# A change to a kernel

A Trainium2 kernel in raw Bass for eight cores. Each change is traced through the code before it is run; then its result is given, and at the end why.

## The inputs

From the reference program:

~~~python
D_MODEL = 1024
BATCH = 2
SEQ = 8192
DEPTH = 4
N_MIXERS = 3
N_META = 16
RMS_EPS = 1e-6
N_HEADS = 16
N_KV_HEADS = 4
HEAD_DIM = 64
GROUP = N_HEADS // N_KV_HEADS
WINDOW = 128
BLOCK = 128
N_BUCKETS = 32
MAX_DISTANCE = 128
CONV_WIDTH = 3
POOL_WINDOWS = (2, 4, 8, 16)
N_POOL_GROUPS = len(POOL_WINDOWS)
POOL_GROUP_DIM = D_MODEL // N_POOL_GROUPS
D_FF = ((8 * D_MODEL + 3 * 256 - 1) // (3 * 256)) * 256
N_ATTN = len(range(0, DEPTH, N_MIXERS))
N_CONV = len(range(1, DEPTH, N_MIXERS))
N_POOL = len(range(2, DEPTH, N_MIXERS))
kernel_name = "hybrid_swa_sink_shortconv_pool_decoder"
def setup_inputs(seed: int = 0) -> dict:
    key = jax.random.key(seed)
    ks = jax.random.split(key, 20)
    f32 = jnp.float32
    qkv_out = (N_HEADS + 2 * N_KV_HEADS) * HEAD_DIM
    nrm = lambda k, shape, s: jax.random.normal(k, shape, f32) * s
    return {
        "x": nrm(ks[0], (BATCH, SEQ, D_MODEL), 1.0),
        "meta_tokens": nrm(ks[1], (N_META, D_MODEL), 1.0),
        "rel_bias_table": nrm(ks[2], (N_BUCKETS, N_HEADS), 0.5),
        "norm_mix": 1.0 + nrm(ks[3], (DEPTH, D_MODEL), 0.02),
        "norm_ffn": 1.0 + nrm(ks[4], (DEPTH, D_MODEL), 0.02),
        "norm_final": 1.0 + nrm(ks[5], (D_MODEL,), 0.02),
        "attn_w_qkv": nrm(ks[6], (N_ATTN, D_MODEL, qkv_out), D_MODEL ** -0.5),
        "attn_b_qkv": nrm(ks[7], (N_ATTN, qkv_out), 0.02),
        "attn_w_o": nrm(ks[8], (N_ATTN, N_HEADS * HEAD_DIM, D_MODEL), (N_HEADS * HEAD_DIM) ** -0.5),
        "attn_b_o": nrm(ks[9], (N_ATTN, D_MODEL), 0.02),
        "attn_sinks": nrm(ks[10], (N_ATTN, N_HEADS), 1.0),
        "conv_w_in": nrm(ks[11], (N_CONV, D_MODEL, 3 * D_MODEL), D_MODEL ** -0.5),
        "conv_w": nrm(ks[12], (N_CONV, CONV_WIDTH, D_MODEL), CONV_WIDTH ** -0.5),
        "conv_w_out": nrm(ks[13], (N_CONV, D_MODEL, D_MODEL), D_MODEL ** -0.5),
        "pool_w": nrm(ks[14], (N_POOL, N_POOL_GROUPS, POOL_GROUP_DIM, POOL_GROUP_DIM), POOL_GROUP_DIM ** -0.5),
        "pool_scale": 1.0 + nrm(ks[15], (N_POOL, D_MODEL), 0.1),
        "ffn_w_gate": nrm(ks[16], (DEPTH, D_MODEL, D_FF), D_MODEL ** -0.5),
        "ffn_w_up": nrm(ks[17], (DEPTH, D_MODEL, D_FF), D_MODEL ** -0.5),
        "ffn_w_down": nrm(ks[18], (DEPTH, D_FF, D_MODEL), D_FF ** -0.5),
    }
~~~

## The kernel

This version passes the check below. Parts that the changes do not touch are left out, as marked.

~~~python
import os
import numpy as np
import concourse.bass as bass
import concourse.mybir as mybir
from concourse.bass_utils import run_bass_kernel_spmd
F32 = mybir.dt.float32
BF16 = mybir.dt.bfloat16
AF = mybir.ActivationFunctionType
ALU = mybir.AluOpType
D = 1024
KC = 8
DFF = 2816
FC = 22
NMETA = 16
# ... lines 15 to 21 left out
RING_ELEMS = 2048
NSLOT = 6
class _Rec:
    def __getattr__(self, name):
        def f(*a, **kw):
            return (name, a, kw)
        return f
_I = _Rec()
# ... lines 30 to 34 left out
class Prog:
# ... lines 36 to 46 left out
    def op(self, eng, fn, reads=(), writes=(), inc=True, dma=None):
# ... lines 48 to 63 left out
        for d in (raw, war):
            for k, v in d.items():
                if k == eng and (eng == "pe" or dma is not None):
                    continue
                if seen.get(k, 0) < v:
                    seen[k] = v
                    waits.append((k, v))
# ... lines 71 to 86 left out
        self.q[eng].append((waits, fn, incinfo))
        return tok
    def alias(self, old_bufs, new_bufs):
        toks = []
        for o in old_bufs:
            if o.lw is not None:
                toks.append(o.lw)
            toks.extend(o.rd)
        for n in new_bufs:
            n.rd.extend(toks)
    def emit(self, nc, final_waits):
        sems = {}
        for k in list(self.cnt.keys()):
            sems[k] = nc.alloc_semaphore("s_" + str(k).replace(" ", "").replace("'", "").replace("(", "").replace(")", "").replace(",", "_"))
        qmap = {"pe": "tensor", "act": "scalar", "dve": "vector", "pool": "gpsimd", "sp": "sync"}
        with nc.Block() as block:
            for eng in self.ENGS:
                lst = self.q[eng]
                fw = final_waits if eng == "sp" else ()
# ... lines 106 to 133 left out
LEFT = 144
XT = LEFT + 144 + CHUNK
NLAYER = 4
NPASS = 3
PASS = (
    dict(c0=0, n=800, tiles=((0, 416), (416, 384)), b0=-3, hb=(-2, 10)),
    dict(c0=800, n=640, tiles=((0, 320), (320, 320)), b0=4, hb=(10, 20)),
    dict(c0=1440, n=768, tiles=((0, 384), (384, 384)), b0=9, hb=(20, 32)),
)
NT = 800
LAST_TILES0 = ((160, 320), (480, 320))
NVS = 8
# ... lines 146 to 148 left out
def _keys(c0, c1, g=32):
    return range(c0 // g, (c1 - 1) // g + 1)
def _hbcol(p, j):
# ... lines 152 to 159 stand in the diff
    for cost, step in main:
        step()
        done += cost
        while i < n and (i + 1) * total <= done * n * 1.0001:
            side[i]()
            i += 1
    while i < n:
        side[i]()
        i += 1
def build():
    nc = bass.Bass("TRN2", target_bir_lowering=False)
    P = Prog()
    B = P.buf
    def din(name, shape):
        return nc.dram_tensor(name, list(shape), F32, kind="ExternalInput").ap()
    x_d = din("x", [128, KC, XT])
# ... lines 176 to 187 left out
    eb_d = din("bias_band", [128, 2 * 4 * 512])
    ebf_d = din("bias_first", [128, 4 * 256])
# ... lines 190 to 197 left out
    def sb(name, shape, dt=F32):
        return nc.alloc_sbuf_tensor("sb_" + name, list(shape), dt)
    h = sb("h", [128, KC, HCOLS])
    abm_raw = sb("abm", [128, KC * NT], BF16)
    abm = abm_raw[:].rearrange("p (k t) -> p k t", k=KC)
    abf = sb("abf", [128, KC, NT], BF16)
    qt_raw = sb("qt", [128, KC * NT], BF16)
    qt = qt_raw[:].rearrange("p (k t) -> p k t", k=KC)
    gbf_raw = sb("gbf", [128, 8 * NT], BF16)
    gbf = gbf_raw[:].rearrange("p (k t) -> p k t", k=8)
    abl = gbf_raw[:, 0:KC * 160].rearrange("p (k t) -> p k t", k=KC)
# ... lines 209 to 213 left out
    ring = sb("ring", [128, NSLOT, RING_ELEMS], BF16)
# ... lines 215 to 219 left out
    eb = sb("eb", [128, 2 * 4 * 512])
    ebm = sb("ebm", [64, 256])
# ... lines 222 to 233 left out
    ebf = scr[:, 0:1024]
    xl = scr[:, 1024:1024 + KC * LEFT].rearrange("p (k t) -> p k t", k=KC)
# ... lines 236 to 239 left out
    NPT = 4
# ... lines 241 to 244 left out
    yf = [r[:, 0:KC * 384 * 2].bitcast(F32).rearrange("p (k w) -> p k w", k=KC) for r in (abm_raw, qt_raw)]
    ps = [nc.alloc_psum_tensor("ps%d" % i, [128, 512], F32) for i in range(8)]
    psb = [B("ps", i) for i in range(8)]
    def gcol(kind, l):
        i = {"mix": l, "ffn": 4 + l, "fin": 8}[kind]
        return gam[:, i * KC:(i + 1) * KC]
    def hk(k, c0, c1):
        return [B("h", k, i) for i in _keys(c0, c1)]
    def tk(name, k, c0, c1):
        return [B(name, k, i) for i in _keys(c0, c1)]
    def tall(name, c0=0, c1=NT):
        return [B(name, k, i) for k in range(KC) for i in _keys(c0, c1)]
# ... lines 257 to 263 left out
    def nxt(name, pool=(0, 1)):
        i = rot.get(name, 0)
        rot[name] = i + 1
        return pool[i % len(pool)]
    def sload(dst, src, sem, *keys):
        bs = [B(*k) for k in keys]
        P.op("sp", _I.dma_start(out=dst, in_=src), writes=bs, dma=sem)
        return bs
    claim("scr", [B("ebf"), B("xl")])
    sload(gam[:], gam_d, "s0", ("gam",))
# ... lines 274 to 285 stand in the diff
    for r in (SINK_ROW, 64 + SINK_ROW):
# ... lines 287 to 301 stand in the diff
    P.op("dve", _I.memset(kt[:], 0.0), writes=[b for pr in range(2) for b in ktk(pr, 0, KTC)])
    P.op("dve", _I.memset(va[:, 0, :], 0.0), writes=[B("va", 0)])
    P.op("dve", _I.memset(vbe[:], 0.0), writes=[B("vbe", s) for s in range(NVS)])
    P.op("dve", _I.memset(vbo[:], 0.0), writes=[B("vbo", s) for s in range(NVS)])
    P.op("dve", _I.memset(zcar[:], 0.0), writes=[B("zcar", c) for c in range(KC)])
    P.op("dve", _I.memset(acar[:], 0.0), writes=[B("acar", c) for c in range(KC)])
# ... lines 308 to 315 stand in the diff
        st = {}
        def square(k):
# ... lines 318 to 345 left out
        steps = [lambda k=k: square(k) for k in range(KC + 1)] + [root]
        if dst is not None:
            steps += [lambda k=k: scale(k) for k in range(KC)]
        return steps, st
    def h_tile(p, t):
# ... lines 351 to 367 stand in the diff
        steps = []
        for t in out_tiles(l, p):
            src, keys = h_tile(p, t)
            steps += norm_steps(src, keys, t[1], gcol("ffn", l), lambda k, t=t: abf[:, k, t[0]:t[0] + t[1]],
                                lambda k, t=t: tk("abf", k, t[0], t[0] + t[1]))[0]
        return steps
    def h_add(p, t, m, bank, scalar_ap=None, mult=False, rd=()):
        c0 = PASS[p]["c0"] + t[0]
        n = t[1]
        dst = h[:, m, c0:c0 + n]
        keys = hk(m, c0, c0 + n)
        if scalar_ap is None:
            P.op("dve", _I.tensor_tensor(out=dst, in0=ps[bank][:, 0:n], in1=dst, op=ALU.add),
                 reads=[psb[bank]] + keys, writes=keys)
        else:
            P.op("dve", _I.scalar_tensor_tensor(out=dst, in0=ps[bank][:, 0:n], scalar=scalar_ap, in1=dst,
                                                op0=(ALU.mult if mult else ALU.add), op1=ALU.add),
                 reads=[psb[bank]] + keys + list(rd), writes=keys)
    MAIN6 = (0, 1, 2, 3, 4, 5)
# ... lines 387 to 392 stand in the diff
                                 rhs=src[:, k, t[0]:t[0] + t[1]], start=(k == 0), stop=(k == nk - 1)),
                 reads=[B("ring", s)] + tk(sname, k, t[0], t[0] + t[1]), writes=[psb[bank]], inc=(k == nk - 1))
    FGRP = ((0, 8), (8, 7), (15, 7))
    def ffn_gu(l, p, g):
        steps = []
        j0, nj = FGRP[g]
        slot = {}
        def step(jj, ti, t):
            if ti == 0:
# ... lines 402 to 408 stand in the diff
            P.op("act", _I.activation(out=sgt[:, si, 0:n], in_=ps[bg][:, 0:n], func=AF.Silu),
                 reads=[psb[bg]], writes=[B("sgt", si)])
            P.op("dve", _I.tensor_tensor(out=gbf[:, jj, t[0]:t[0] + n], in0=ps[bu][:, 0:n], in1=sgt[:, si, 0:n], op=ALU.mult),
                 reads=[psb[bu], B("sgt", si)], writes=tk("gbf", jj, t[0], t[0] + n))
        for jj in range(nj):
# ... lines 414 to 420 stand in the diff
        tiles = out_tiles(l, p)
# ... lines 422 to 428 stand in the diff
        if tile_major:
            order.sort(key=lambda x: x[1])
        for m, ti in order:
            t = tiles[ti]
            steps.append((nj * t[1], lambda m=m, ti=ti, t=t: step(m, ti, t)))
        return steps
    def proj_out(l, p, kind, j):
        steps = []
        tiles = out_tiles(l, p)
        if kind == 2:
            slot = {}
            def pstep(m, t):
# ... lines 441 to 447 stand in the diff
                                         rhs=qt[:, m // 2 * 2 + cc, t[0]:t[0] + t[1]], start=(cc == 0), stop=(cc == 1)),
                         reads=[B("ring", s)] + tk("qt", m // 2 * 2 + cc, t[0], t[0] + t[1]), writes=[psb[bank]], inc=(cc == 1))
                h_add(p, t, m, bank, scalar_ap=psc[:, m:m + 1], mult=True, rd=[B("psc")])
            for t in tiles:
                for m in range(KC):
                    steps.append((2 * t[1], lambda m=m, t=t: pstep(m, t)))
            return steps
        w_d = ao_d[j] if kind == 0 else co_d
        slot = {}
# ... lines 457 to 463 stand in the diff
            else:
                h_add(p, t, m, bank)
        for t in tiles:
            for m in range(KC):
                steps.append((KC * t[1], lambda m=m, t=t: step(m, t)))
        return steps
    def bcast_last(ap, n):
        return bass.AP(ap.tensor, ap.offset, [list(d) for d in ap.ap] + [[0, n]])
    def kcol(p, pos):
        b = pos // 128
        return 192 * (b - PASS[p]["b0"]) + 64 + pos - 128 * b
    def vslot(p, b):
        return b - PASS[p]["b0"]
# ... lines 477 to 487 stand in the diff
                    sr = bcast_last(srow.rearrange("p (v g) -> p v g", v=4), 64)
                    dst = eb[r:r + 1, par * 2048:(par + 1) * 2048].rearrange("p (v c x) -> p v c x", v=4, c=2)[:, :, 1, :]
                    P.op("act", _I.activation(out=dst.rearrange("p v (g q) -> p v g q", g=4), in_=sr, func=AF.Exp),
                         reads=[B("sinkst", r), B("eb")], writes=[B("eb")])
                    P.op("act", _I.activation(out=ebf[r:r + 1, :].rearrange("p (v g q) -> p v g q", v=4, g=4), in_=sr, func=AF.Exp),
                         reads=[B("sinkst", r), B("ebf")], writes=[B("ebf")])
                if l == 0:
                    r = SINK_ROW
# ... lines 496 to 502 stand in the diff
                P.op("dve", _I.tensor_copy(out=kt[:, :, 64:192], in_=kt[:, :, c:c + 128]),
                     reads=[b for pr in range(2) for b in ktk(pr, c, c + 128)],
                     writes=[b for pr in range(2) for b in ktk(pr, 64, 192)])
                P.op("dve", _I.tensor_copy(out=va[:, 0, :], in_=va[:, nb - 1, :]),
                     reads=[B("va", nb - 1)], writes=[B("va", 0)])
        steps.append((0, prelude))
        slot = {}
# ... lines 510 to 516 stand in the diff
                 reads=[psb[bank], B("attb")], writes=tk("qt", c, t[0], t[0] + t[1]))
# ... lines 518 to 524 stand in the diff
                    P.op("pe", _I.matmul(ps[bank][:, 0:LEFT], lhsT=ring[:, slot["k"], off:off + 128], rhs=abl[:, k, 0:LEFT],
                                         start=(k == 0), stop=(k == KC - 1)),
                         reads=[B("ring", slot["k"]), B("abl")], writes=[psb[bank]], inc=(k == KC - 1))
                a, n, pos = 0, LEFT, -LEFT - 144
            else:
                group(bank, t[1], slot["k"], pr * KC * 128, abm, "abm", t)
                a, n, pos = 0, t[1], PASS[p]["c0"] + t[0] - (NMETA + 144)
                if p == 0 and t[0] == 0:
                    src = ps[bank][:, 0:NMETA]
                    src = bass.AP(src.tensor, src.offset, [list(src.ap[0]), [0, NVS + 1], [1, NMETA]])
# ... lines 535 to 539 left out
            while a < n:
                c = kcol(p, pos)
                if pos % 128 == 0 and n - a >= 128:
# ... lines 543 to 545 left out
                    src = ps[bank][:, a:a + nb * 128].rearrange("p (b t) -> p b t", b=nb)
                    keys = [x for i in range(nb) for x in ktk(pr, c + 192 * i, c + 192 * i + 128)]
                    w = nb * 128
                else:
                    w = min(n - a, 128 - pos % 128)
                    dst, src, keys = kt[:, pr, c:c + w], ps[bank][:, a:a + w], ktk(pr, c, c + w)
                P.op("act", _I.activation(out=dst, in_=src, func=AF.Identity, bias=attb[:, j, 8 + pr:9 + pr], scale=1.0),
                     reads=[psb[bank], B("attb")], writes=keys)
                a, pos = a + w, pos + w
        def vmm(lhs, lkeys, r0, rows):
# ... lines 556 to 562 stand in the diff
                     reads=[B("ring", s)] + lkeys(k), writes=[psb[bank]], inc=(k == KC - 1))
            return bank
        def vmeta():
            bank = vmm(lambda k: abm[:, k, 0:NMETA], lambda k: tk("abm", k, 0, NMETA), 0, NMETA)
            P.op("dve", _I.tensor_tensor(out=vm[:], in0=ps[bank][0:NMETA, 0:256], in1=attbv[0:NMETA, j, :], op=ALU.add),
                 reads=[psb[bank], B("attbv")], writes=[B("vm")])
            src = bass.AP(vm[:].tensor, vm[:].offset, [list(vm[:].ap[0]), [0, NVS], [1, 256]])
            P.op("dve", _I.tensor_copy(out=vbe[0:NMETA, :, :], in_=src), reads=[B("vm")], writes=[B("vbe", s) for s in range(NVS)])
            P.op("dve", _I.tensor_copy(out=vbo[64:64 + NMETA, :, :], in_=src), reads=[B("vm")], writes=[B("vbo", s) for s in range(NVS)])
        def vstep(b):
            r0, rows = 0, 128
            if l == 0 and p == 0 and b < -1:
                if b == -3:
                    r0, rows, c = 96, 32, 0
                else:
                    c = 32
                bank = vmm(lambda k: abl[:, k, c:c + rows], lambda k: [B("abl")], r0, rows)
            else:
                c = 160 + 128 * b if p == 0 else 128 * (b - PASS[p]["b0"] - 1)
                bank = vmm(lambda k: abm[:, k, c:c + 128], lambda k: tk("abm", k, c, c + 128), 0, 128)
            s = vslot(p, b)
            P.op("dve", _I.tensor_tensor(out=va[r0:r0 + rows, s, :], in0=ps[bank][r0:r0 + rows, 0:256],
                                         in1=attbv[r0:r0 + rows, j, :], op=ALU.add),
                 reads=[psb[bank], B("attbv")], writes=[B("va", s)])
        def vspread(s0, s1):
            if s1 <= s0:
                return
            P.op("dve", _I.tensor_copy(out=vbo[0:64, s0:s1, :], in_=va[64:128, s0:s1, :]),
# ... lines 591 to 607 stand in the diff
            steps.append((2048, lambda b=b: vstep(b)))
# ... lines 609 to 621 stand in the diff
        def ktap(hf, pr, c):
            return kt[hf * 64:(hf + 1) * 64, pr, c:c + 128]
        def front(it):
            jb, pr, qc, nq = it
            st = {"it": it}
            W = 4 * nq
            sb_ = [nxt("S", SBANKS), nxt("S", SBANKS)]
# ... lines 629 to 635 stand in the diff
                cols = (kcol(p, 64 * (jb - 1)), kcol(p, 64 * (jb - 2)))
            for ch in range(2):
                for hf in range(2):
                    w = ktap(hf, pr, cols[ch])
                    rk = ktk(pr, cols[ch], cols[ch] + 128)
                    P.op("pe", _I.matmul(ps[sb_[hf]][:, ch * 256:ch * 256 + W].rearrange("p (g q) -> p g q", g=4), lhsT=w,
                                         rhs=qt[hf * 64:(hf + 1) * 64, 4 * pr:4 * pr + 4, qc:qc + nq], start=True, stop=True),
                         reads=rk + [x for c in range(4) for x in tk("qt", 4 * pr + c, qc, qc + nq)],
                         writes=[psb[sb_[hf]]], inc=(ch == 1))
            for hf in range(2):
                kv = 2 * pr + hf
# ... lines 647 to 652 stand in the diff
                e0 = (par * 4 + kv) * 512
                def mul(r0, r1, c0, c1, tab, tkey, scalar=None):
                    if scalar is None:
                        P.op("dve", _I.tensor_tensor(out=Pt[r0:r1, pb[hf], c0:c1], in0=ps[bank][r0:r1, c0:c1], in1=tab, op=ALU.mult),
                             reads=[psb[bank], B(tkey)], writes=[B("Pt", pb[hf])])
                    else:
                        P.op("dve", _I.scalar_tensor_tensor(out=Pt[r0:r1, pb[hf], c0:c1], in0=ps[bank][r0:r1, c0:c1],
                                                            scalar=flags[r0:r1, 1:2], in1=tab, op0=ALU.mult, op1=ALU.mult),
                             reads=[psb[bank], B(tkey), B("flags")], writes=[B("Pt", pb[hf])])
# ... lines 662 to 674 left out
                else:
                    src = ps[bank][:, 0:512].rearrange("p (c w) -> p c w", c=2)
                    dst = Pt[:, pb[hf], :].rearrange("p (c w) -> p c w", c=2)
                    tab = eb[:, e0:e0 + 512].rearrange("p (c g q) -> p c g q", c=2, g=4)
                    for ch in range(2):
                        P.op("dve", _I.tensor_tensor(out=dst[:, ch, 0:W].rearrange("p (g q) -> p g q", g=4),
                                                     in0=src[:, ch, 0:W].rearrange("p (g q) -> p g q", g=4),
                                                     in1=tab[:, ch, :, o:64], op=ALU.mult),
                             reads=[psb[bank], B("eb")], writes=[B("Pt", pb[hf])])
            if par == 0:
                st["va"] = vslot(p, jb // 2 - 1)
                st["vb"] = (vbe, "vbe", vslot(p, jb // 2))
# ... lines 687 to 693 stand in the diff
            ob = nxt("O", OBANKS)
            st["ob"] = ob
# ... lines 696 to 718 left out
        def back(st):
            jb, pr, qc, nq = st["it"]
            W = 4 * nq
            ob, ri = st["ob"], st["ri"]
            if jb == "m":
                W, chunks = 128, range(8)
            else:
                chunks = range(4 * pr, 4 * pr + 4)
            P.op("dve", _I.tensor_tensor(out=qt[:, chunks[0]:chunks[-1] + 1, qc:qc + nq],
                                         in0=ps[ob][:, 0:W].rearrange("p (g q) -> p g q", q=nq),
                                         in1=rden[:, ri, 0:W].rearrange("p (g q) -> p g q", q=nq), op=ALU.mult),
                 reads=[psb[ob], B("rden", ri)], writes=[x for c in chunks for x in tk("qt", c, qc, qc + nq)])
        def front_m(it):
            st = {"it": it}
            sb_ = [nxt("S", SBANKS), nxt("S", SBANKS)]
            pb = [nxt("pt", range(NPT)) for _ in range(2)]
            st["pb"] = pb
            for pr in range(2):
                for hf in range(2):
                    P.op("pe", _I.matmul(ps[sb_[hf]][0:64, pr * 64:(pr + 1) * 64].rearrange("p (g q) -> p g q", g=4),
                                         lhsT=kt[hf * 64:(hf + 1) * 64, pr, 0:64],
                                         rhs=qt[hf * 64:(hf + 1) * 64, 4 * pr:4 * pr + 4, 0:NMETA], start=True, stop=True),
                         reads=ktk(pr, 0, 64) + [x for c in range(4) for x in tk("qt", 4 * pr + c, 0, NMETA)],
                         writes=[psb[sb_[hf]]], inc=(pr == 1))
# ... lines 743 to 754 stand in the diff
            for what in range(2):
                for pr in range(2):
                    for hf in range(2):
                        kv = 2 * pr + hf
                        w = vbe[0:64, 0, kv * 64:(kv + 1) * 64] if what == 0 else ones64[0:64, :]
                        P.op("pe", _I.matmul(ps[ob][hf * 64:(hf + 1) * 64, what * 256 + pr * 64:what * 256 + (pr + 1) * 64], lhsT=w,
                                             rhs=Pt[0:64, st["pb"][hf], pr * 64:(pr + 1) * 64], start=True, stop=True),
                             reads=[B("vbe", 0), B("ones64"), B("Pt", st["pb"][hf])], writes=[psb[ob]],
                             inc=(what == 1 and pr == 1 and hf == 1))
# ... lines 764 to 777 stand in the diff
        def prelude():
            if p == 0:
                claim("scr", [B("zt", i) for i in range(2)] + [B("cacc", i) for i in range(2)])
        def step(c, ti, t):
            n = t[1]
            banks = []
            for part in range(3):
# ... lines 785 to 791 stand in the diff
            zi = nxt("zt")
            si = nxt("sgt")
            P.op("act", _I.copy(out=sgt[:, si, 0:n], in_=ps[bU][:, 0:n]), reads=[psb[bU]], writes=[B("sgt", si)])
            P.op("dve", _I.tensor_copy(out=zt[:, zi, 0:2], in_=zcar[:, c, :]), reads=[B("zcar", c)], writes=[B("zt", zi)])
            P.op("dve", _I.tensor_tensor(out=zt[:, zi, 2:2 + n], in0=ps[bC][:, 0:n], in1=sgt[:, si, 0:n], op=ALU.mult),
                 reads=[psb[bC], B("sgt", si)], writes=[B("zt", zi)])
            P.op("dve", _I.tensor_copy(out=zcar[:, c, :], in_=zt[:, zi, n:n + 2]), reads=[B("zt", zi)], writes=[B("zcar", c)])
            P.op("dve", _I.tensor_scalar_mul(out=cacc[:, zi, 0:n], in0=zt[:, zi, 0:n], scalar1=cw[:, c:c + 1]),
                 reads=[B("zt", zi), B("cw")], writes=[B("cacc", zi)])
            for tap in (1, 2):
                P.op("dve", _I.scalar_tensor_tensor(out=cacc[:, zi, 0:n], in0=zt[:, zi, tap:tap + n],
                                                    scalar=cw[:, tap * KC + c:tap * KC + c + 1], in1=cacc[:, zi, 0:n],
                                                    op0=ALU.mult, op1=ALU.add),
                     reads=[B("zt", zi), B("cw"), B("cacc", zi)], writes=[B("cacc", zi)])
            P.op("dve", _I.tensor_tensor(out=qt[:, c, t[0]:t[0] + n], in0=ps[bB][:, 0:n], in1=cacc[:, zi, 0:n], op=ALU.mult),
                 reads=[psb[bB], B("cacc", zi)], writes=tk("qt", c, t[0], t[0] + n))
        steps.append((0, prelude))
        for c in range(KC):
            for ti, t in enumerate(PASS[p]["tiles"]):
# ... lines 811 to 817 stand in the diff
        def one(k, t, src, keys, st):
            n = t[1]
            W = NMETA + n
            ri = st["ri"]
            ki = nxt("afk")
            P.op("dve", _I.tensor_copy(out=afk[:, ki, 0:NMETA], in_=acar[:, k, :]), reads=[B("acar", k)], writes=[B("afk", ki)])
            P.op("dve", _I.scalar_tensor_tensor(out=afk[:, ki, NMETA:W], in0=src(k), scalar=gcol("mix", l)[:, k:k + 1],
                                                in1=rstd[:, ri, 0:n], op0=ALU.mult, op1=ALU.mult),
                 reads=keys(k) + [B("rstd", ri), B("gam")], writes=[B("afk", ki)])
# ... lines 827 to 842 left out
            okeys = tk("qt", k, t[0], t[0] + n)
            P.op("dve", _I.scalar_tensor_tensor(out=qt[:, k, t[0]:t[0] + n], in0=pls[:, last, NMETA:W], scalar=1.0 / w,
                                                in1=afk[:, ki, NMETA:W], op0=ALU.mult, op1=ALU.subtract),
                 reads=[B("pls", last), B("afk", ki)], writes=okeys)
            if p == 0 and t[0] == 0:
                M2 = 2 * NMETA
                P.op("dve", _I.tensor_tensor(out=pls[:, last, NMETA:M2], in0=pls[:, last, NMETA:M2],
                                             in1=pic[:, k * NMETA:(k + 1) * NMETA], op=ALU.mult),
# ... lines 851 to 863 stand in the diff
        P.op("dve", _I.tensor_scalar_mul(out=tmpb[:], in0=h[:, :, 0:NMETA], scalar1=flags[:, 0:1]),
             reads=[x for k in range(KC) for x in hk(k, 0, NMETA)] + [B("flags")], writes=[B("tmpb")])
        P.op("dve", _I.scalar_tensor_tensor(out=h[:, :, c:c + NMETA], in0=h[:, :, c:c + NMETA], scalar=flags[:, 1:2],
                                            in1=tmpb[:], op0=ALU.mult, op1=ALU.add),
# ... lines 868 to 890 stand in the diff
    def mixer_prep(i):
        if i >= N:
# ... lines 893 to 937 stand in the diff
    return 4 * (2 * (c // 4)) + c % 4, 4 * (2 * (c // 4) + 1) + c % 4
def _pairs(a):
    n = a.shape[0]
    return np.ascontiguousarray(a.reshape(n // 2, 2, 128, -1).transpose(0, 2, 1, 3)).reshape(n // 2, 128, -1)
def _prep_shared(inp):
# ... lines 943 to 949 left out
    gu = np.empty((4, FC, 128, 2, KC, 128), np.float32)
    dn = np.zeros((4, 3, 4, 128, 2 * 8 * 128), np.float32)
# ... lines 952 to 955 left out
        for g, (j0, nj) in enumerate(((0, 8), (8, 7), (15, 7))):
# ... lines 957 to 992 left out
    eb = np.empty((128, 2, 2, 16, 64), np.float32)
# ... lines 994 to 999 left out
    eb = eb.reshape(128, 2, 2, 4, 4, 64).transpose(0, 1, 3, 2, 4, 5)
# ... lines 1001 to 1061 left out
~~~

## The check

Each version is built for the chip and then run in the instruction-level simulator with its race detector on. The run must end, and the outputs must be finite and agree with the reference within bounds. A version can fail by a data race, a semaphore race, a deadlock, NaN or inf, wrong values, a read of memory that it has not written, or a refusal by the build. The simulator fills memory that was never written with NaN and refuses most reads of bytes that still belong to an earlier tile.

## Change 1, to the kernel above

~~~diff
--- before.py
+++ after.py
@@ -152,8 +152,8 @@
     if p == 0:
         return 32 + 64 * (j + 2)
     return 64 * (j - PASS[p]["hb"][0])
-def _run(main, side=()):
-    total = float(sum(c for c, _ in main)) or 1.0
+def _run(main, side=(), share=1.0):
+    total = (float(sum(c for c, _ in main)) or 1.0) * share
     done = 0.0
     i = 0
     n = len(side)
@@ -274,12 +274,10 @@
     hall = lambda c0, c1: [("h", k, i) for k in range(KC) for i in _keys(c0, c1)]
     x_of = lambda c0, c1: x_d[:, :, LEFT + c0 - NMETA:LEFT + c1 - NMETA]
     sload(h[:, :, 0:NMETA], meta_d, "x0", ("h0m",))
-    sload(h[:, 0:4, NMETA:416], x_of(NMETA, 416)[:, 0:4, :], "x0", ("h0a",))
-    sload(h[:, 4:8, NMETA:416], x_of(NMETA, 416)[:, 4:8, :], "x0", ("h0b",))
+    for a in range(0, KC, 2):
+        sload(h[:, a:a + 2, NMETA:416], x_of(NMETA, 416)[:, a:a + 2, :], "x0", ("h0", a))
     for key in hall(0, 416):
         B(*key).lw = ("x0", P.cnt["x0"])
-    sload(xl, x_d[:, :, 0:LEFT], "x1", ("xl",))
-    sload(h[:, :, 416:800], x_of(416, 800), "x2", *hall(416, 800))
     small = []
     small += sload(attb[:], ab_d.rearrange("l p c -> p l c"), "s1", ("attb",))
     small += sload(attbv[:], abv_d.rearrange("l p c -> p l c"), "s1", ("attbv",))
@@ -287,15 +285,19 @@
         small += sload(sinkst[r:r + 1, :], sink_d.rearrange("l c -> (l c)").unsqueeze(0), "s1", ("sinkst", r))
     small += sload(flags[:], flag_d, "s1", ("flags",))
     small += sload(ebm[:], ebm_d, "s1", ("ebm",))
-    small += sload(ebf, ebf_d, "s1", ("ebf",))
-    small += sload(eb[:], eb_d, "s1", ("eb",))
     small += sload(cw[:], cw_d, "s1", ("cw",))
     small += sload(psc[:], psc_d, "s1", ("psc",))
     small += sload(pic[:], pic_d, "s1", ("pic",))
     for b in small:
         b.lw = ("s1", P.cnt["s1"])
-    sload(h[:, :, 800:1440], x_of(800, 1440), "x3", *hall(800, 1440))
-    sload(h[:, :, 1440:2208], x_of(1440, 2208), "x4", *hall(1440, 2208))
+    sload(xl, x_d[:, :, 0:LEFT], "x1", ("xl",))
+    sload(h[:, :, 416:800], x_of(416, 800), "x2", *hall(416, 800))
+    sload(ebf, ebf_d, "s2", ("ebf",))
+    sload(eb[:], eb_d, "s3", ("eb",))
+    def load_rest(i):
+        c0, c1 = ((800, 1440), (1440, 2208))[i]
+        P.op("sp", _I.dma_start(out=h[:, :, c0:c1], in_=x_of(c0, c1)), reads=tk("qt", 7, 0, 32),
+             writes=[B(*key) for key in hall(c0, c1)], dma="x%d" % (3 + i))
     P.op("dve", _I.memset(onesb[:], 1.0 / 1024.0), writes=[B("onesb")])
     P.op("dve", _I.memset(ones64[:], 1.0), writes=[B("ones64")])
     P.op("dve", _I.memset(epsb[:], EPS), writes=[B("epsb")])
@@ -308,8 +310,9 @@
     unit_ctr = [0]
     def load_unit(src_ap, nelem):
         s = unit_ctr[0] % NSLOT
+        after = [B("h", 0, 0)] if unit_ctr[0] == 2 else []
         unit_ctr[0] += 1
-        P.op("pool", _I.dma_start(out=ring[:, s, 0:nelem], in_=src_ap), writes=[B("ring", s)], dma=("ring", s))
+        P.op("pool", _I.dma_start(out=ring[:, s, 0:nelem], in_=src_ap), reads=after, writes=[B("ring", s)], dma=("ring", s))
         return s
     ctr = {"sq": 0, "nrm": 0}
     def norm_steps(hsrc, hkeys, n, g, dst, dkeys):
@@ -351,17 +354,18 @@
         c0 = PASS[p]["c0"] + t[0]
         return (lambda k: h[:, k, c0:c0 + t[1]]), (lambda k: hk(k, c0, c0 + t[1]))
     def norm_mix(l, p):
-        steps = []
+        parts = []
         for t in PASS[p]["tiles"]:
             src, keys = h_tile(p, t)
-            steps += norm_steps(src, keys, t[1], gcol("mix", l), lambda k, t=t: abm[:, k, t[0]:t[0] + t[1]],
-                                lambda k, t=t: tk("abm", k, t[0], t[0] + t[1]))[0]
+            parts.append(norm_steps(src, keys, t[1], gcol("mix", l), lambda k, t=t: abm[:, k, t[0]:t[0] + t[1]],
+                                lambda k, t=t: tk("abm", k, t[0], t[0] + t[1]))[0])
         if l == 0 and p == 0:
-            steps += norm_steps(lambda k: xl[:, k, :], lambda k: [B("xl")], LEFT, gcol("mix", 0),
+            left = norm_steps(lambda k: xl[:, k, :], lambda k: [B("xl")], LEFT, gcol("mix", 0),
                                 lambda k: abl[:, k, 0:LEFT], lambda k: [B("abl")])[0]
-            steps.append(lambda: P.op("dve", _I.tensor_copy(out=abl[:, :, LEFT:160], in_=abm[:, :, 16:32]),
+            left.append(lambda: P.op("dve", _I.tensor_copy(out=abl[:, :, LEFT:160], in_=abm[:, :, 16:32]),
                                       reads=tall("abm", 16, 32), writes=[B("abl")]))
-        return steps
+            parts.append(left)
+        return parts
     def out_tiles(l, p):
         return LAST_TILES0 if (l == NLAYER - 1 and p == 0) else PASS[p]["tiles"]
     def norm_ffn(l, p):
@@ -387,6 +391,7 @@
     MAIN3 = (0, 1, 2)
     SBANKS = (3, 4, 5)
     OBANKS = (6, 7)
+    main_banks = [MAIN6]
     def group(bank, n, s, off, src, sname, t, nk=KC, rows=128):
         for k in range(nk):
             P.op("pe", _I.matmul(ps[bank][:, 0:n], lhsT=ring[:, s, off + k * 128:off + k * 128 + 128],
@@ -402,7 +407,7 @@
                 slot[jj] = load_unit(gu_d[l, j0 + jj], 2 * KC * 128)
             s = slot[jj]
             n = t[1]
-            bg, bu = nxt("main", MAIN6), nxt("main", MAIN6)
+            bg, bu = nxt("main", main_banks[0]), nxt("main", main_banks[0])
             group(bg, n, s, 0, abf, "abf", t)
             group(bu, n, s, KC * 128, abf, "abf", t)
             si = nxt("sgt")
@@ -414,7 +419,7 @@
             for ti, t in enumerate(out_tiles(l, p)):
                 steps.append((16 * t[1], lambda jj=jj, ti=ti, t=t: step(jj, ti, t)))
         return steps
-    def ffn_dn(l, p, g, banks, tile_major=False):
+    def ffn_dn(l, p, g, tile_major=False):
         steps = []
         nj = FGRP[g][1]
         slot = {}
@@ -422,7 +427,7 @@
         def step(m, ti, t):
             if m // 2 not in slot:
                 slot[m // 2] = load_unit(dn_d[l, g, m // 2][:, 0:2 * nj * 128], 2 * nj * 128)
-            bank = nxt("main", banks)
+            bank = nxt("main", main_banks[0])
             group(bank, t[1], slot[m // 2], (m % 2) * nj * 128, gbf, "gbf", t, nk=nj)
             h_add(p, t, m, bank)
         order = [(m, ti) for m in range(KC) for ti in range(len(tiles))]
@@ -441,7 +446,7 @@
                 if "s" not in slot:
                     slot["s"] = load_unit(pw_d, 4 * 2 * 256)
                 s = slot["s"]
-                bank = nxt("main", MAIN6)
+                bank = nxt("main", main_banks[0])
                 for cc in range(2):
                     off = (m // 2 * 2 + cc) * 256 + (m % 2) * 128
                     P.op("pe", _I.matmul(ps[bank][:, 0:t[1]], lhsT=ring[:, s, off:off + 128],
@@ -457,7 +462,7 @@
         def step(m, t):
             if m // 2 not in slot:
                 slot[m // 2] = load_unit(w_d[m // 2], 2 * KC * 128)
-            bank = nxt("main", MAIN6)
+            bank = nxt("main", main_banks[0])
             group(bank, t[1], slot[m // 2], (m % 2) * KC * 128, qt, "qt", t)
             if kind == 0:
                 h_add(p, t, m, bank, scalar_ap=attb[:, j, 10 + m:11 + m], rd=[B("attb")])
@@ -477,11 +482,14 @@
     def attn_in(l, j, p):
         steps = []
         tiles = PASS[p]["tiles"]
-        def prelude():
+        def tables():
             if p == 0:
                 if l > 0:
                     claim("scr", [B("ebf")])
                     P.op("sp", _I.dma_start(out=ebf, in_=ebf_d), writes=[B("ebf")], dma=("ebf", l))
+                else:
+                    P.op("act", _I.activation(out=eb[:], in_=eb[:], func=AF.Exp), reads=[B("eb")], writes=[B("eb")])
+                    P.op("act", _I.activation(out=ebm[:], in_=ebm[:], func=AF.Exp), reads=[B("ebm")], writes=[B("ebm")])
                 P.op("act", _I.activation(out=ebf, in_=ebf, func=AF.Exp), reads=[B("ebf")], writes=[B("ebf")])
                 for par, r in ((0, SINK_ROW), (1, 64 + SINK_ROW)):
                     srow = sinkst[r:r + 1, j * 16:(j + 1) * 16]
@@ -496,7 +504,8 @@
                     srow = sinkst[r:r + 1, j * 16:(j + 1) * 16]
                     P.op("act", _I.activation(out=ebm[r:r + 1, :].rearrange("p (a q) -> p a q", a=16), in_=bcast_last(srow, NMETA), func=AF.Exp),
                          reads=[B("sinkst", r), B("ebm")], writes=[B("ebm")])
-            else:
+        def prelude():
+            if p > 0:
                 pp = PASS[p - 1]
                 nb = PASS[p]["b0"] + 1 - pp["b0"]
                 c = 64 + (nb - 1) * 192
@@ -510,7 +519,7 @@
         def qstep(c, t):
             if c // 2 not in slot:
                 slot[c // 2] = load_unit(aq_d[j, c // 2], 2 * KC * 128)
-            bank = nxt("main", MAIN6)
+            bank = nxt("main", main_banks[0])
             group(bank, t[1], slot[c // 2], (c % 2) * KC * 128, abm, "abm", t)
             P.op("act", _I.activation(out=qt[:, c, t[0]:t[0] + t[1]], in_=ps[bank][:, 0:t[1]], func=AF.Identity,
                                       bias=attb[:, j, c:c + 1], scale=1.0),
@@ -518,7 +527,7 @@
         def kstep(pr, t, left=False):
             if "k" not in slot:
                 slot["k"] = load_unit(ak_d[j], 2 * KC * 128)
-            bank = nxt("main", MAIN6)
+            bank = nxt("main", main_banks[0])
             if left:
                 for k in range(KC):
                     off = pr * KC * 128 + k * 128
@@ -556,7 +565,7 @@
             if "v" not in slot:
                 slot["v"] = load_unit(av_d[j], KC * 256)
             s = slot["v"]
-            bank = nxt("main", MAIN6)
+            bank = nxt("main", main_banks[0])
             for k in range(KC):
                 P.op("pe", _I.matmul(ps[bank][r0:r0 + rows, 0:256], lhsT=lhs(k), rhs=ring[:, s, k * 256:(k + 1) * 256],
                                      start=(k == 0), stop=(k == KC - 1)),
@@ -591,17 +600,33 @@
                  reads=[B("va", s) for s in range(s0, s1)], writes=[B("vbo", s) for s in range(s0, s1)])
             P.op("dve", _I.tensor_copy(out=vbe[64:128, s0:s1, :], in_=va[0:64, s0:s1, :]),
                  reads=[B("va", s) for s in range(s0, s1)], writes=[B("vbe", s) for s in range(s0, s1)])
+        if l == 0 and p == 0:
+            parts = []
+            for ti, t in enumerate(tiles):
+                part = [(8 * t[1], lambda c=c, t=t: qstep(c, t)) for c in range(KC)]
+                for pr in range(2):
+                    part.append((8 * t[1], lambda pr=pr, t=t: kstep(pr, t)))
+                    if ti == 0:
+                        part.append((8 * LEFT, lambda pr=pr: kstep(pr, None, True)))
+                if ti == 0:
+                    part.append((2048, vmeta))
+                blocks = range(-3, 2) if ti == 0 else range(2, 5)
+                part += [(2048, lambda b=b: vstep(b)) for b in blocks]
+                part.append((0, lambda a=vslot(p, blocks[0]), b=vslot(p, blocks[-1]) + 1: vspread(a, b)))
+                if ti == 0:
+                    part.append((0, tables))
+                parts.append(part)
+            return parts
+        steps.append((0, tables))
         for c in range(KC):
             for t in out_tiles(l, p):
                 steps.append((8 * t[1], lambda c=c, t=t: qstep(c, t)))
         for pr in range(2):
-            if l == 0 and p == 0:
-                steps.append((8 * LEFT, lambda pr=pr: kstep(pr, None, True)))
             for t in tiles:
                 steps.append((8 * t[1], lambda pr=pr, t=t: kstep(pr, t)))
         if p == 0:
             steps.append((2048, vmeta))
-            blocks = range(-3 if l == 0 else -1, 5)
+            blocks = range(-1, 5)
         else:
             blocks = range(PASS[p]["b0"] + 1, PASS[p]["hb"][1] // 2)
         for b in blocks:
@@ -609,13 +634,17 @@
         s0 = vslot(p, blocks[0]) if p == 0 else 0
         steps.append((0, lambda: vspread(s0, vslot(p, blocks[-1]) + 1)))
         return steps
-    def attn_core(l, p):
+    def attn_core(l, p, part=None):
         items = []
+        j0, j1 = PASS[p]["hb"]
         if p == 0 and l == 0:
-            items.append(("m", 0, 0, NMETA))
-            items += [(-3, pr, 16, 16) for pr in range(2)]
-        j0, j1 = PASS[p]["hb"]
-        if p == 0 and l > 0:
+            if part == 0:
+                items.append(("m", 0, 0, NMETA))
+                items += [(-3, pr, 16, 16) for pr in range(2)]
+                j1 = 4
+            else:
+                j0 = 4
+        elif p == 0:
             j0 = 0
         for jb in range(j0, j1):
             items += [(jb, pr, _hbcol(p, jb), 64) for pr in range(2)]
@@ -629,7 +658,6 @@
             pb = [nxt("pt", range(NPT)) for _ in range(2)]
             st["pb"] = pb
             par = jb % 2
-            o = 64 - nq
             if par == 0:
                 cols = (kcol(p, 64 * (jb - 2)), kcol(p, 64 * jb) - 64)
             else:
@@ -647,6 +675,14 @@
                 bank = sb_[hf]
                 S = ps[bank][:, 0:512] if nq == 64 else ps[bank][:, 0:512].rearrange("p (c w) -> p c w", c=2)[:, :, 0:W]
                 P.op("act", _I.activation(out=S, in_=S, func=AF.Exp, scale=0.125), reads=[psb[bank]], writes=[psb[bank]])
+            st["sb"] = sb_
+            return st
+        def weigh(st):
+            jb, pr, qc, nq = st["it"]
+            W = 4 * nq
+            sb_, pb = st["sb"], st["pb"]
+            par = jb % 2
+            o = 64 - nq
             for hf in range(2):
                 kv = 2 * pr + hf
                 bank = sb_[hf]
@@ -687,7 +723,6 @@
             else:
                 st["va"] = vslot(p, jb // 2)
                 st["vb"] = (vbo, "vbo", vslot(p, jb // 2 - 1))
-            return st
         def mid(st):
             jb, pr, qc, nq = st["it"]
             W = 4 * nq
@@ -743,12 +778,17 @@
             for hf in range(2):
                 S = ps[sb_[hf]][0:64, 0:128]
                 P.op("act", _I.activation(out=S, in_=S, func=AF.Exp, scale=0.125), reads=[psb[sb_[hf]]], writes=[psb[sb_[hf]]])
+            st["sb"] = sb_
+            return st
+        def weigh_m(st):
+            sb_, pb = st["sb"], st["pb"]
+            for hf in range(2):
+                S = ps[sb_[hf]][0:64, 0:128]
                 for pr in range(2):
                     kv = 2 * pr + hf
                     P.op("dve", _I.tensor_tensor(out=Pt[0:64, pb[hf], pr * 64:(pr + 1) * 64], in0=S[:, pr * 64:(pr + 1) * 64],
                                                  in1=ebm[:, kv * 64:(kv + 1) * 64], op=ALU.mult),
                          reads=[psb[sb_[hf]], B("ebm")], writes=[B("Pt", pb[hf])])
-            return st
         def mid_m(st):
             ob = nxt("O", OBANKS)
             st["ob"] = ob
@@ -764,14 +804,17 @@
             invert(st, 128, 256)
         states = {}
         n = len(items)
-        def step(i):
+        def first(i):
             if i < n:
                 states[i] = (front_m if items[i][0] == "m" else front)(items[i])
+            if 0 <= i - 2 < n:
+                back(states[i - 2])
+        def second(i):
+            if i < n:
+                (weigh_m if items[i][0] == "m" else weigh)(states[i])
             if 0 <= i - 1 < n:
                 (mid_m if items[i - 1][0] == "m" else mid)(states[i - 1])
-            if 0 <= i - 2 < n:
-                back(states[i - 2])
-        return [lambda i=i: step(i) for i in range(n + 2)]
+        return [lambda i=i, f=f: f(i) for i in range(n + 2) for f in (first, second)]
     def conv_in(l, p):
         steps = []
         slot = {}
@@ -785,7 +828,7 @@
                 i = 3 * c + part
                 if i // 2 not in slot:
                     slot[i // 2] = load_unit(ci_d[i // 2], 2 * KC * 128)
-                bank = nxt("main", MAIN6)
+                bank = nxt("main", main_banks[0])
                 banks.append(bank)
                 group(bank, n, slot[i // 2], (i % 2) * KC * 128, abm, "abm", t)
             bB, bC, bU = banks
@@ -811,7 +854,7 @@
                 steps.append((24 * t[1], lambda c=c, ti=ti, t=t: step(c, ti, t)))
         return steps
     def pool_mix(l, p):
-        steps = []
+        parts = []
         def prelude():
             if p == 0:
                 claim("scr", [B("afk", i) for i in range(2)] + [B("pls", i) for i in range(3)])
@@ -851,13 +894,12 @@
                      reads=[B("pls", last), B("pic")], writes=[B("pls", last)])
                 P.op("dve", _I.tensor_tensor(out=qt[:, k, 0:NMETA], in0=pls[:, last, NMETA:M2], in1=afk[:, ki, NMETA:M2], op=ALU.subtract),
                      reads=[B("pls", last), B("afk", ki)], writes=okeys)
-        steps.append(prelude)
         for t in PASS[p]["tiles"]:
             src, keys = h_tile(p, t)
             stats, st = norm_steps(src, keys, t[1], None, None, None)
-            steps += stats
-            steps += [lambda k=k, t=t, src=src, keys=keys, st=st: one(k, t, src, keys, st) for k in range(KC)]
-        return steps
+            parts.append(stats + [lambda k=k, t=t, src=src, keys=keys, st=st: one(k, t, src, keys, st) for k in range(KC)])
+        parts[0].insert(0, prelude)
+        return parts
     def blend():
         c = NMETA + 128
         keys = [x for k in range(KC) for x in hk(k, c, c + NMETA)]
@@ -868,23 +910,22 @@
              reads=[B("tmpb"), B("flags")] + keys, writes=keys)
     out_sems = []
     def final(p, regions):
-        steps = []
+        parts = []
         for t, r in zip(out_tiles(NLAYER - 1, p), regions):
             src, keys = h_tile(p, t)
             key = B("yf", r)
             def begin(r=r, key=key):
                 name = ("abm", "qt")[r]
                 P.alias(tall(name), [key])
-            steps.append(begin)
-            steps += norm_steps(src, keys, t[1], gcol("fin", 0), lambda k, r=r, t=t: yf[r][:, k, 0:t[1]], lambda k, key=key: [key])[0]
+            steps = [begin] + norm_steps(src, keys, t[1], gcol("fin", 0), lambda k, r=r, t=t: yf[r][:, k, 0:t[1]], lambda k, key=key: [key])[0]
             def store(r=r, t=t, key=key):
                 o = PASS[p]["c0"] + t[0] - (NMETA + 144)
                 sem = ("outq", len(out_sems))
                 out_sems.append(sem)
                 P.op("sp", _I.dma_start(out=out_d[:, :, o:o + t[1]], in_=yf[r][:, :, 0:t[1]]), reads=[key], dma=sem)
                 P.alias([key], tall(("abm", "qt")[r]))
-            steps.append(store)
-        return steps
+            parts.append(steps + [store])
+        return parts
     N = NLAYER * NPASS
     def lp(i):
         return i // NPASS, i % NPASS
@@ -893,45 +934,79 @@
             return []
         l, p = lp(i)
         kind = l % 3
-        steps = [blend] if (p == 0 and kind in (1, 2)) else []
-        return steps + (pool_mix(l, p) if kind == 2 else norm_mix(l, p))
+        parts = pool_mix(l, p) if kind == 2 else norm_mix(l, p)
+        if p == 0 and kind in (1, 2):
+            parts[0].insert(0, blend)
+        return parts
     def mixer_in(i):
+        if i >= N:
+            return []
         l, p = lp(i)
         kind = l % 3
         if kind == 0:
             return attn_in(l, l // 3, p)
         return conv_in(l, p) if kind == 1 else []
-    def mixer_core(i):
-        l, p = lp(i)
-        return attn_core(l, p) if l % 3 == 0 else []
+    def has_core(i):
+        return i < N and lp(i)[0] % 3 == 0
     def mixer_out(i):
         l, p = lp(i)
         return proj_out(l, p, l % 3, l // 3)
-    for step in mixer_prep(0):
+    def split(steps, cuts):
+        total = float(sum(cuts))
+        out, a, acc = [], 0, 0.0
+        for c in cuts:
+            acc += c
+            b = int(round(len(steps) * acc / total))
+            out.append(steps[a:b])
+            a = b
+        return out
+    def beside(main, core, more=()):
+        if core:
+            main_banks[0] = MAIN3
+        _run(main, core + list(more))
+        main_banks[0] = MAIN6
+    def ffn(i):
+        l, p = lp(i)
+        prep = mixer_prep(i + 2)
+        if l == NLAYER - 1 and p > 0:
+            prep = final(p - 1, ((0, 0), (0, 1))[p - 1]) + prep
+        core = attn_core(*lp(i + 1)) if has_core(i + 1) else []
+        early = i + 1 < N and not mixer_in(i + 2)
+        nf = norm_ffn(*lp(i + 1)) if early else []
+        preps = prep + [[]] * (3 - len(prep))
+        if early and core:
+            cores = split(core, (8, 7)) + [[]]
+        else:
+            cores = split(core, (8, 7, 7))
+        for g in range(3):
+            _run(ffn_gu(l, p, g), preps[g])
+            if g == 0 and i + 1 < N and not core:
+                _run(mixer_out(i + 1))
+            down = ffn_dn(l, p, g, tile_major=(i == N - 1 and g == 2))
+            beside(down, cores[g], nf if g == 2 else ())
+            if g == 1 and early and core:
+                _run(mixer_out(i + 1))
+        return core and not early, early
+    for step in sum(mixer_prep(0), []):
         step()
-    P.op("act", _I.activation(out=eb[:], in_=eb[:], func=AF.Exp), reads=[B("eb")], writes=[B("eb")])
-    P.op("act", _I.activation(out=ebm[:], in_=ebm[:], func=AF.Exp), reads=[B("ebm")], writes=[B("ebm")])
+    first, second = mixer_in(0)
+    _run(first)
+    load_rest(0)
+    load_rest(1)
+    beside(second, attn_core(0, 0, 0))
+    P.alias([B("abl")], tall("gbf"))
+    out0 = mixer_out(0)
+    beside(out0[0:KC], attn_core(0, 0, 1))
+    _run(out0[KC:], sum(mixer_prep(1), []))
+    _run(mixer_in(1), norm_ffn(0, 0), 0.9)
     for i in range(N):
-        l, p = lp(i)
-        _run(mixer_in(i))
-        for step in mixer_core(i):
-            step()
-        _run(mixer_out(i))
-        for step in norm_ffn(l, p):
-            step()
-        if i == 0:
-            P.alias([B("abl")], tall("gbf"))
-        side = mixer_prep(i + 1) if i + 1 < N else []
-        if l == NLAYER - 1 and p > 0:
-            side = final(p - 1, (0, 0)) + side if p == 1 else side
-        for g in range(3):
-            gu = ffn_gu(l, p, g)
-            dn = ffn_dn(l, p, g, MAIN6, tile_major=(i == N - 1 and g == 2))
-            _run(gu)
-            _run(dn, side if g == 2 else ())
-        if i == N - 1:
-            for step in final(1, (0, 0)) + final(2, (0, 1)):
-                step()
+        out, early = ffn(i)
+        if out:
+            _run(mixer_out(i + 1))
+        if i + 1 < N and not early:
+            _run(mixer_in(i + 2), norm_ffn(*lp(i + 1)), 0.9)
+    for step in sum(final(2, (0, 1)), []):
+        step()
     P.emit(nc, final_waits=tuple(out_sems))
     return nc
 def _heads(c):
~~~

### Trace

1. Hunks in diff order.
 - `_run` gains `share`, which scales the pacing total.
 - The `h` input loads become four DMAs on x0. `xl`, `ebf` and `eb` move later; `ebf` and `eb` get s2 and s3. `load_rest` (x3, x4) waits on `tk("qt", 7, 0, 32)`.
 - `load_unit` number 2 also reads `B("h", 0, 0)`.
 - `norm_mix`, `pool_mix` and `final` return lists of parts, one per tile, plus the left part.
 - `main_banks` switches MAIN6/MAIN3 at every main matmul group.
 - `attn_in` gains `tables`, and for l=0, p=0 returns two parts. `attn_core` gains `part`, and `front` splits off `weigh`.
 - `mixer_prep`, `split`, `beside` and `ffn` form a new order: prep for i+2 and attention for i+1 run inside the FFN of i.

2. Loads. Could x0 be waited on at a partial count? `B(*key).lw = ("x0", P.cnt["x0"])` is set after all five x0 DMAs, so each reader waits for the sum of all five. The Trainium skill says that only the full increment shows landed DMA data; the total supplies that. The keys for 0..416 end at 416/32 = 13 exactly, and 800 and 1440 also divide by 32, so no key is shared with the x2, x3 or x4 loads. s1 now ends after `pic`, and its buffers get the final count; `ebf` and `eb` have a semaphore each.

3. Could `load_rest` hang SP? It is called after `_run(first)`, so `qt` chunk 7 already has a writer, a `qstep` on ACT. That step needs `abm`, from x0, and units of the ring. Nothing in the first part reads columns 800 and up. No cycle appears. Unit 2's read of `B("h", 0, 0)` waits only on x0, issued at the front of SP.

4. First attention in parts. Part 0 takes j below 4. For j=3 the query columns are 32+64*5 = 352 to 416, inside tile 0. Keys run to position 256, column 160+256 = 416, and V blocks -3..1 are done; `vspread(0, 5)` precedes `tables`. Tile 1 then fills blocks 2..4, slots 5..7, while part 0 reads slots up to 4. `tables` now holds the Exp of `eb` and `ebm` before the sink rows are overwritten, and precedes all `weigh` calls. This closes.

5. `front`/`weigh` split. S has three banks, two taken per item: item 0 gets 3,4, item 1 gets 5,3. `weigh(0)` is emitted in `second(0)`, before `front(1)` in `first(1)`, so bank 3 is read before it is rewritten, with `psb` keys on both. `Pt` has four slots: `weigh(1)` takes 2,3 while `mid(0)` reads 0,1. `o`, `par` and `W` are recomputed in `weigh`. `back(i-2)` now comes before `mid(i-1)`, and its O bank is still its own.

6. Banks. `beside` sets MAIN3 = 0..2 only when `core` is non-empty; S uses 3..5, O uses 6,7. The closures read `main_banks[0]` at emission, within `_run`. Moving back to MAIN6 reuses 3..5 under the same `psb` keys. The bank lines of `norm_steps` are left out, so nothing is concluded about them.

7. Order of the mixers. At the end of iteration i, `_run(mixer_in(i + 2), norm_ffn(...))` is emitted when `early` is false. So at the start of `ffn(i)`, `mixer_in(i+1)` is already done, while `mixer_out(i+1)` is still to come. Whatever `mixer_in(i+1)` left in `qt` must survive until then. Does `mixer_prep(i + 2)` respect that?

8. For kind 0 or 1 the prep writes `abm`, whose contents for i+1 have been consumed. For i=1: `mixer_prep(3)` is `norm_mix(1,0)` plus `blend`; `h` of pass 0 was finished by `ffn(0)`. Correct.

9. For kind 2 the prep is `pool_mix`, and `one` ends with `out=qt[:, k, t[0]:t[0] + n]`. Take i=4: `lp(4)` = (1,1), `lp(5)` = (1,2), `lp(6)` = (2,0). After `ffn(3)`, `mixer_in(5)` is `conv_in(1,2)`, non-empty, so it runs there and fills `qt[:, c, 0:768]` with layer 1's gated conv for pass 2.

10. In `ffn(4)`, `has_core(5)` is false, so `core` is []. `prep` is `pool_mix(2,0)` with two parts for tiles (0,416) and (416,384). At g=0, `_run(ffn_gu(l, p, g), preps[g])` emits all of `preps[0]`: the trailing `while i < n` of `_run` flushes every side step. This includes eight `one` calls writing `qt[:, k, 0:416]`. Only then comes `if g == 0 and i + 1 < N and not core: _run(mixer_out(i + 1))`.

11. Does an earlier `mixer_out(5)` exist? `ffn(3)` emits `mixer_out(4)` at g=0; the main loop's `_run(mixer_out(i + 1))` needs `core`. So `mixer_out(5)` occurs once, in `ffn(4)`, after the pooling writes. It is `proj_out(1,2,1,0)`, whose `group(..., qt, "qt", t)` reads `qt[:, k, 0:384]` and 384:768. There is one `qt`; no second copy or rename is printed.

12. The dependency keys order these accesses: the pooling write waits for earlier readers and the projection waits for the pooling write. Hence no race, but the projection multiplies pooled layer-2 features of pass 0 by `conv_w_out`. Tile 0 of pass 2 is wholly replaced, and 32 columns of tile 1 as well. Those finite values are added into `h` columns 1440 onward.

13. The same recurs. In `ffn(5)`, `preps[0]` is `pool_mix(2,1)` tile (0,320), written before `mixer_out(6)` reads pass 0's pooled `qt`; `ffn(6)` does it again with pass 2's tile of 384 before `mixer_out(7)`. The lost conv tile 0 of pass 2 is not rebuilt anywhere. `preps[1]` follows `mixer_out`, so the second tiles are safe apart from the overlap.

14. Remaining places. `final(0, (0, 0))` in `ffn(10)` uses `abm` after `mixer_in(11)`; region 1 for `final(1)` uses `qt` in `ffn(11)`, after `mixer_out(11)` in `ffn(10)`. At i=10, `mixer_in(12)` returns [] and `early` is true, so `mixer_out(11)` follows `cores[1]`, by which time the whole core is emitted. `nf` writes `abf` beside the g=2 down step, after the last `ffn_gu`. `P.alias([B("abl")], tall("gbf"))` precedes `ffn(0)`. All close.

15. Weighing. The `qt` overwrite is certain on every schedule, being an emission order that the tracked dependencies enforce. No hang, race or unwritten read was found before it. A third of layer 1's conv output columns per core is wrong by the size of a full activation, so the outputs should come out finite but outside the bounds.

Verdict before the run: it gives wrong values (chance of passing: 4 in 100).

### Result

The version produced NaN or inf.

~~~text
NonfiniteError: dt.float32@ps6_set+256:[[512, 128], [1, 256]]_acted has 4416 nan elements, 13.4765625%
~~~

## Trying a fix

The message names ps6 columns 256 to 511: 4416 NaN of 32768, which is 69 x 64. `attn_core(0, 2)` has 24 items, hence 52 half-steps; `split` cuts at 19 and 35, both between `first` and `weigh`. Item 9's scores wait in S banks 4 and 5 while the next `ffn_gu` uses MAIN6. `weigh` then reads signed projections; item 9's O turn is 47 + 9 = 56, ps6. Negative denominators likely become NaN in the left-out `invert`. `split(core, (8, 7, 7))` set it off. Even cuts would still leave an O bank awaiting `back`, likely exposed to `norm_steps`. A drained pipeline at each cut avoids both, so items are split instead. Separately, steps 10 and 13 found `qt` overwritten before `mixer_out`; the projection moves ahead of that prep.

~~~diff
--- before.py
+++ after.py
@@ -635,5 +635,5 @@
         steps.append((0, lambda: vspread(s0, vslot(p, blocks[-1]) + 1)))
         return steps
-    def attn_core(l, p, part=None):
+    def attn_core(l, p, part=None, cut=None):
         items = []
         j0, j1 = PASS[p]["hb"]
@@ -649,4 +649,6 @@
         for jb in range(j0, j1):
             items += [(jb, pr, _hbcol(p, jb), 64) for pr in range(2)]
+        if cut is not None:
+            items = split(items, cut[0])[cut[1]]
         def ktap(hf, pr, c):
             return kt[hf * 64:(hf + 1) * 64, pr, c:c + 128]
@@ -971,16 +973,14 @@
         if l == NLAYER - 1 and p > 0:
             prep = final(p - 1, ((0, 0), (0, 1))[p - 1]) + prep
-        core = attn_core(*lp(i + 1)) if has_core(i + 1) else []
+        core = has_core(i + 1)
         early = i + 1 < N and not mixer_in(i + 2)
         nf = norm_ffn(*lp(i + 1)) if early else []
         preps = prep + [[]] * (3 - len(prep))
-        if early and core:
-            cores = split(core, (8, 7)) + [[]]
-        else:
-            cores = split(core, (8, 7, 7))
+        cuts = (8, 7) if early else (8, 7, 7)
+        cores = [attn_core(*lp(i + 1), cut=(cuts, g)) if core and g < len(cuts) else [] for g in range(3)]
         for g in range(3):
-            _run(ffn_gu(l, p, g), preps[g])
             if g == 0 and i + 1 < N and not core:
                 _run(mixer_out(i + 1))
+            _run(ffn_gu(l, p, g), preps[g])
             down = ffn_dn(l, p, g, tile_major=(i == N - 1 and g == 2))
             beside(down, cores[g], nf if g == 2 else ())
~~~

Each piece now runs its own two tail rounds, so no scores or O bank outlive a `beside` call before `ffn_gu` and the prep begin. 24 items split as 9, 7, 8, and 20 as 7, 7, 6. The projection of i+1 reads `qt` before pooling for i+2 writes it; its `h` columns are another pass's. The remaining risk lies in left-out lines of `norm_steps` and `invert`, or in a value fault the NaN hid. Chance of passing: 84 in 100.

The patched version passed the check.

The pass confirms the two edits together; neither was tested alone, and the patched version was not run on a chip. It cures the fault, giving up the overlap of attention items across cuts. The message does not tell which cut raised the NaN, since items 9 and 17 were both cut and both take ps6. "24 items split as 9, 7, 8" misses `ffn(10)`: 13 and 11. What `norm_steps` and `invert` do was guessed at left-out lines.

## Why change 1 failed

The rule comes from the code: `psb` keys order the accesses to a bank but do not preserve a value that is still to be read. Before the change, one `step(i)` held `front` with its multiply, and the whole core was emitted before any later main group, so no MAIN6 group could fall between them. A chip would compute the same bad weights, since the printed order itself is wrong.

The trace in hindsight. No step worked out `split`. Step 5 checked `front` and `weigh` only as neighbours, and step 6 passed the switch with "Moving back to MAIN6 reuses 3..5 under the same `psb` keys", assuming that ordered reuse is safe reuse. The other split lists come out even: 44 steps cut at 16 and 30, and the last 52-step list, with cuts (8, 7), at 28.

Step 15's forecast that "the outputs should come out finite" fails: the bank overwrite happens in `ffn(1)`, well before the `qt` overwrite in `ffn(4)`. Its "A third of layer 1's conv output columns" is also false: by step 12's own count 384 + 32 = 416 of the 2208 columns are replaced, under a fifth.

The `qt` overwrite of steps 9 to 13 is a real second fault by the printed order, though the failing run very likely stopped before it, and no run showed it alone. The patched version does not have it: without a core, `mixer_out(i + 1)` is emitted before `ffn_gu` and `preps[0]`.

To carry over. When a list of pipelined steps is cut so that other work that may write the same PSUM banks is emitted between the pieces, compute each cut index and list which banks hold a live value there.
